# A change to a kernel

A Trainium2 kernel in Tile. Each change is traced through the code before it is run; then its result is given, and at the end why.

## The inputs

From the reference program:

~~~python
D_MODEL = 1024
BATCH = 1
SEQ = 2048
DEPTH = 2
DEC_BATCH = 8
DEC_SEQ = 4
PAST_LEN = 4096
PAGE_SIZE = 128
N_A_LAYERS = DEPTH // 2
N_B_LAYERS = DEPTH - N_A_LAYERS
EXPAND = 2
BRANCH_WIDTH = EXPAND * D_MODEL
A_HEADS = 4
A_KEY_WIDTH = D_MODEL // 2
A_HEAD_DK = A_KEY_WIDTH // A_HEADS
A_HEAD_DV = BRANCH_WIDTH // A_HEADS
A_GATE_RANK = 16
A_GATE_NORMALIZER = 16.0
A_CHUNK = 64
A_IN_WIDTH = 2 * A_KEY_WIDTH + 2 * BRANCH_WIDTH + A_GATE_RANK
B_HEAD_DIM = 64
B_HEADS = BRANCH_WIDTH // B_HEAD_DIM
B_KV_HEADS = 4
B_GROUP = B_HEADS // B_KV_HEADS
B_KV_WIDTH = B_KV_HEADS * B_HEAD_DIM
B_IN_WIDTH = 2 * BRANCH_WIDTH
WINDOW = 128
SWA_BLOCK = 128
ROPE_THETA = 10000.0
RMS_EPS = 1e-6
kernel_name = 'yoco_gla_swa_sink_decoder_step'
_drawn_inputs = setup_inputs
def setup_inputs(seed: int = 0) -> dict:
    key = jax.random.key(seed)
    ks = jax.random.split(key, 24)
    def nrm(k, shape, scale):
        return jax.random.normal(k, shape, jnp.float32) * scale
    win_buf = min(WINDOW, PAST_LEN)
    return {
        'x_prompt': nrm(ks[0], (BATCH, SEQ, D_MODEL), 1.0),
        'x_sample': nrm(ks[1], (DEC_BATCH, DEC_SEQ, D_MODEL), 1.0),
        'state_gla': nrm(ks[2], (N_A_LAYERS, DEC_BATCH, A_HEADS, A_HEAD_DK, A_HEAD_DV), 0.5),
        'cache_swa_k': nrm(ks[3], (DEC_BATCH, win_buf, B_KV_HEADS, B_HEAD_DIM), 1.0),
        'cache_swa_v': nrm(ks[4], (DEC_BATCH, win_buf, B_KV_HEADS, B_HEAD_DIM), 1.0),
        'a_norm': 1.0 + nrm(ks[5], (N_A_LAYERS, D_MODEL), 0.02),
        'a_w_in': nrm(ks[6], (N_A_LAYERS, D_MODEL, A_IN_WIDTH), D_MODEL ** -0.5),
        'a_w_gate2': nrm(ks[7], (N_A_LAYERS, A_GATE_RANK, A_KEY_WIDTH), A_GATE_RANK ** -0.5),
        'a_b_gate': nrm(ks[8], (N_A_LAYERS, A_KEY_WIDTH), 0.1),
        'a_out_norm': 1.0 + nrm(ks[9], (N_A_LAYERS, A_HEAD_DV), 0.02),
        'a_w_out': nrm(ks[10], (N_A_LAYERS, BRANCH_WIDTH, D_MODEL), BRANCH_WIDTH ** -0.5),
        'kv_norm': 1.0 + nrm(ks[11], (D_MODEL,), 0.02),
        'w_k': nrm(ks[12], (D_MODEL, B_KV_WIDTH), D_MODEL ** -0.5),
        'w_v': nrm(ks[13], (D_MODEL, B_KV_WIDTH), D_MODEL ** -0.5),
        'k_norm': 1.0 + nrm(ks[14], (B_HEAD_DIM,), 0.02),
        'b_norm': 1.0 + nrm(ks[15], (N_B_LAYERS, D_MODEL), 0.02),
        'b_w_in': nrm(ks[16], (N_B_LAYERS, D_MODEL, B_IN_WIDTH), D_MODEL ** -0.5),
        'b_q_norm': 1.0 + nrm(ks[17], (N_B_LAYERS, B_HEAD_DIM), 0.02),
        'b_sinks': nrm(ks[18], (N_B_LAYERS, B_HEADS), 0.5),
        'b_w_out': nrm(ks[19], (N_B_LAYERS, BRANCH_WIDTH, D_MODEL), BRANCH_WIDTH ** -0.5),
    }
def setup_inputs(seed=0):
    import zlib
    import numpy as np
    out = dict(_drawn_inputs(seed))
    spreads = {}
    factors = {'a_out_norm': 5.524,
     'kv_norm': 2.755,
     'k_norm': 2.936,
     'b_norm': 8.0,
     'b_q_norm': 8.0,
     'b_sinks': 58.857}
    for name, (base, spread) in spreads.items():
        noise = np.random.default_rng([zlib.crc32(name.encode()), seed]).standard_normal(out[name].shape)
        drawn = base * np.exp(spread * noise) if base else spread * noise
        out[name] = __import__('jax').numpy.asarray(drawn.astype(out[name].dtype))
    for name, factor in factors.items():
        out[name] = (out[name] * factor).astype(out[name].dtype)
    return out
~~~

## The kernel

This version passes the check below. Parts that the changes do not touch are left out, as marked.

~~~python
from contextlib import ExitStack
import numpy as np
import concourse.bass as bass
import concourse.tile as tile
from concourse import mybir
from concourse.masks import make_identity
F32 = mybir.dt.float32
F16 = mybir.dt.float16
BF16 = mybir.dt.bfloat16
U8 = mybir.dt.uint8
AF = mybir.ActivationFunctionType
ALU = mybir.AluOpType
# ... lines 13 to 15 left out
P = 128
# ... lines 17 to 19 left out
NBL = 4
KT = D // P
AH, DK, DV = 4, 128, 512
RANK = 16
HD = 64
NKV = 4
# ... lines 26 to 45 left out
NW = 12
# ... lines 47 to 52 left out
PR = (1, 4, 2, 0)
# ... lines 54 to 64 left out
def _body(tc, nc, cp, sb, ps, dr, i, o):
    uniq = [0]
    def nm(s):
        uniq[0] += 1
        return f"{s}_{uniq[0]}"
    def T(tag, shape, dt, bufs=None):
        return sb.tile(shape, dt, tag=tag, name=nm(tag), **({} if bufs is None else {"bufs": bufs}))
# ... lines 72 to 76 left out
    def order(x):
        if pin[0] and pin[1] is not None:
# ... lines 79 to 87 left out
    fixed = [True]
    class Queue:
        def __init__(self, engine):
            self.engine = engine
        def __getattr__(self, name):
            f = getattr(self.engine, name)
            def call(*a, **k):
                x = f(*a, **k)
                return tc.keep_in_program_order(x) if fixed[0] else x
# ... lines 97 to 109 left out
    def gain(t, src, load):
        load(t, src.rearrange("(k p) -> p k", p=P))
        dve.tensor_scalar(t, t, SW, None, ALU.mult)
    gs_a, gs_kv, gs_b = (C(n, [P, KT], F32) for n in ("gsa", "gskv", "gsb"))
    gs_o = C("gso", [P, 4], F32)
    gain(gs_a, i["a_norm"][0], nc.scalar.dma_start)
# ... lines 116 to 123 left out
    def weave(main, fill):
        main, fill = list(main), list(fill)
        done = 0
        for n, f in enumerate(main):
            f()
            upto = len(fill) * (n + 1) // len(main)
            for g in fill[done:upto]:
                g()
            done = upto
        for g in fill[done:]:
            g()
    def run(steps):
        for f in steps:
            f()
    def mix(a, b):
        out = []
        weave([lambda f=f: out.append(f) for f in a], [lambda f=f: out.append(f) for f in b])
        return out
    def behind(steps, n):
        def one(f):
            with tc.high_priority(offset=-n):
                f()
        return [lambda f=f: one(f) for f in steps]
    def rsqrt(ss, n, a, b, k=1, r=None):
        m = T("rs_m", [P, 8], F32, 4)
        r = T("rs_r", [P, 8], F32, 6) if r is None else r
# ... lines 150 to 152 left out
    def split(dst, src, sc=None, eng=dve, put=lambda x: x):
        hi, lo = dst
        if sc is None:
            act(hi, src, AF.Copy)
            eng.tensor_tensor(lo, src, hi, ALU.subtract)
        else:
            put(act(hi, src, AF.Copy, scale=sc))
            dve.scalar_tensor_tensor(lo, src, sc, hi, ALU.mult, ALU.subtract)
    pending = []
    def flush():
        while pending:
            pending.pop(0)()
    class Unit:
        def __init__(self, parts, ncol, gs, kts, groups=0):
            self.ncol, self.t, self.pre, self.groups = ncol, None, None, groups
            self.parts, self.gs, self.kts = parts, gs, list(kts)
        def steps(self):
            if self.pre is not None:
                return [self.fetch]
            return [lambda half=half: self.load(half) for half in range(2)]
        def raw(self, half, raw=None):
            ncol, gs = self.ncol, self.gs
            nk = 512 // ncol
            raw = T("wraw", [P, 512], F32, 3) if raw is None else raw
            for n, (off, w, src) in enumerate(self.parts):
                if self.groups:
                    g, z = self.groups, len(self.parts)
                    to = raw.rearrange("p (g z d) -> p z g d", z=z, g=g)[:, n]
                    sync.dma_start(to, src[half * P : (half + 1) * P].rearrange("p (g d) -> p g d", g=g))
                    continue
                sync.dma_start(
                    raw.rearrange("p (k c) -> p k c", c=ncol)[:, :, off : off + w],
                    src[half * nk * P : (half + 1) * nk * P].rearrange("(k p) c -> p k c", p=P),
                )
            return raw
        def convert(self, half, raw, dst, put=lambda x: x):
            ncol, gs = self.ncol, self.gs
            nk = 512 // ncol
            if gs is None:
                split((dst(0), dst(1)), raw, SW, put=put)
                return
            for n in range(nk):
                d = slice(n * ncol, (n + 1) * ncol)
                k = self.kts[half * nk + n]
                split((dst(0)[:, d], dst(1)[:, d]), raw[:, d], gs[:, k : k + 1], put=put)
        def load(self, half, raw=None):
            if self.t is None:
                self.t = T("W", [P, 2, 1024], F16, NW)
            self.convert(half, self.raw(half) if raw is None else raw, lambda hl: self.t[:, hl, half * 512 : half * 512 + 512])
        def prepare(self):
            uniq[0] += 1
            self.pre = dr.tile([P, 2, 1024], F16, tag=f"pre{uniq[0]}", name=f"pre{uniq[0]}")
            def one(half):
                raw = self.raw(half)
                flush()
                def rest():
                    t = T("pst", [P, 2, 512], F16, 2)
                    self.convert(half, raw, lambda hl: t[:, hl], tc.keep_in_program_order)
                    pool.dma_start(self.pre[:, :, half * 512 : half * 512 + 512], t)
                pending.append(rest)
            return behind([lambda half=half: one(half) for half in range(2)], 200)
        def fetch(self):
            self.t = T("W", [P, 2, 1024], F16, NW)
            sync.dma_start(self.t, self.pre)
        def __call__(self, k, hl, s):
            return self.t.rearrange("p z (k c) -> p z k c", c=self.ncol)[:, hl, k, s]
    ALL = slice(0, None)
    class Cols:
        def __init__(self, w, c0, ncol, gs, ng):
            self.per = 1024 // ncol
            self.units = []
            for u in range(w.shape[0] // P // self.per):
                k0 = u * self.per
                self.units.append(Unit([(0, ncol, w[k0 * P : (k0 + self.per) * P, c0 : c0 + ncol])], ncol, gs, [(k0 + n) % ng for n in range(self.per)]))
        def steps(self):
            return [f for u in self.units for f in u.steps()]
        def prepare(self):
            return [f for u in self.units for f in u.prepare()]
        def __call__(self, kt, hl, s=ALL):
            return self.units[kt // self.per](kt % self.per, hl, s)
        def cols(self, n):
            return [lambda kt, hl, x=x: self(kt, hl, slice(x * P, (x + 1) * P)) for x in range(n)]
    PASSES = ((0, 0), (0, 1), (1, 0))
    def proj_steps(out, lhs, rhs, nk, per=4):
        todo = [(k, n, a, b) for k in range(nk) for n, (a, b) in enumerate(PASSES)]
        box = []
        def step(part):
            if not box:
                box.append(out())
# ... lines 242 to 244 left out
    def norm_T(xh, n, dst, flat=False):
# ... lines 246 to 251 left out
        xt = [T("ogT", [P, D], F16, 2) for _ in range(2)]
        for half in range(2):
            cs = slice(half * 512, half * 512 + 512)
            split((xt[0][:n, cs], xt[1][:n, cs]), xh[half], r[:n, 0:1])
# ... lines 256 to 261 left out
    uT = [T("uT", [P, KT, 2, 512], F16, 4) for _ in range(NBL - 1)] + [None]
# ... lines 263 to 267 left out
    gl = T("gl", [6 * RANK, NBL, 512], F16, 1)
    gls = C("gls", [6 * RANK, SMP], F16)
    def split_wg():
        pool.tensor_tensor(wg_raw, wg_raw, gs_a.unsqueeze(2).to_broadcast([P, KT, RANK]), ALU.mult)
        pool.tensor_copy(wg[:, :, :RANK], wg_raw)
        pool.tensor_tensor(wg[:, :, RANK : 2 * RANK], wg_raw, wg[:, :, :RANK], ALU.subtract)
# ... lines 274 to 278 left out
    def split_w2():
        raw = w2_raw
        act(w2, raw, AF.Copy, scale=SW)
        lo = slice(2 * RANK, 4 * RANK)
        dve.scalar_tensor_tensor(w2[lo], raw[lo], SW, w2[lo], ALU.mult, ALU.subtract)
# ... lines 284 to 287 left out
    def glow(u, n, dst, pg=None):
        if pg is None:
            pg = PT("tr", [P, 512], bufs=2)
            glow_mm(pg, u, slice(0, n))
        act(dst, pg[: 6 * RANK, :n], AF.Copy, scale=DESC * SQ)
        lo = slice(4 * RANK, 6 * RANK)
        dve.scalar_tensor_tensor(dst[lo], pg[lo, :n], DESC * SQ, dst[lo], ALU.mult, ALU.subtract)
    def logs(g, h, n, bt, between=None):
# ... lines 296 to 299 left out
        act(t[:, :n], pz[:, :n], AF.Abs, bias=bgate[:, h : h + 1], scale=sc)
        act(t[:, :n], t[:, :n], AF.Tanh, scale=0.5)
        act(t[:, :n], t[:, :n], AF.Ln, bias=half_b[:, 0:1], scale=0.5)
        z = T("E", [P, 512], F32, 2)
        dve.tensor_scalar(z[:, :n], pz[:, :n], bgate[:, AH + h : AH + h + 1], 0.0, ALU.add, ALU.min)
        if between is not None:
            between()
        dve.scalar_tensor_tensor(z[:, :n], z[:, :n], sc, t[:, :n], ALU.mult, ALU.add)
        act(bt, z[:, :n], AF.Exp, scale=1.0 / 16)
    def decays(g, h, between=None):
        d1, dt = T("bt", [P, 512], F32, 2), T("bt", [P, 512], F32, 2)
        logs(g, h, 512, d1, between)
        out, at = {1: d1}, [0]
        def pair(m):
            k = 512 // m
            two = out[m // 2].rearrange("p (b z) -> p b z", z=2)
            out[m] = dt[:, at[0] : at[0] + k]
            pool.tensor_tensor(out[m], two[:, :, 0], two[:, :, 1], ALU.mult)
            at[0] += k
        steps = [lambda m=m: pair(m) for m in (2, 4, 8, 16, 32, 64, 128)]
        if between is not None:
            return out, steps
        run(steps)
        return out
    class Norm:
        def __init__(self, c, x, tags, side):
            self.c, self.x, self.tags, self.side = c, x, tags, side
        def load(self):
            if self.x is None:
                t = T("W", [P, D], F32, NW)
                self.xh = [t[:, :512], t[:, 512:]]
            else:
                self.xh = [T(tag, [P, 512], F32, 4 if tag in ("v", "sg") else 2) for tag in self.x]
            for half in range(2):
                sync.dma_start(self.xh[half], i["x_prompt"][0, self.c * P : (self.c + 1) * P, half * 512 : half * 512 + 512])
        def square(self):
            ss = T("ss", [P, 3], F32, 4)
            act(T("og", [P, 512], BF16, 1), self.xh[0], AF.Square, accum_out=ss[:, 0:1])
            if self.side:
# ... lines 339 to 343 left out
        def split(self):
            self.xt = [T(tag, [P, D], F16, 2) for tag in self.tags]
            for half in range(2):
                cs = slice(half * 512, half * 512 + 512)
                split((self.xt[0][:, cs], self.xt[1][:, cs]), self.xh[half], self.r[:, 0:1])
        def turn_pe(self):
            self.pt = [PT("o", [P, KT, P], F16, bufs=2) for _ in range(2)]
# ... lines 351 to 353 left out
        def put(self):
            s = slice(self.c * P, self.c * P + P)
            act(uT[0][:, :, 0, s], self.pt[0], AF.Copy)
            dve.tensor_copy(uT[0][:, :, 1, s], self.pt[1])
        def turn(self):
# ... lines 359 to 361 left out
    def u_steps(j):
        def chunk(c):
            if uT[j] is None:
                uT[j] = T("uT", [P, KT, 2, 512], F16, 4)
            t = T("W", [P, D], F32, NW)
# ... lines 367 to 371 left out
    def glow_u(j):
        glow(uT[j], 512, gl[:, j])
    xs_in = i["x_sample"].flatten_outer_dims()
    def us_step():
        t = T("W", [SMP, D], F32, NW)
# ... lines 377 to 382 left out
    def head_weights(h):
        w = HeadW()
        w.qk = [
            Unit([(0, P, w_in[u * 512 : u * 512 + 512, h * P : (h + 1) * P]), (P, P, w_in[u * 512 : u * 512 + 512, 512 + h * P : 512 + (h + 1) * P])], 256, gs_a, range(u * 4, u * 4 + 4))
            for u in range(2)
        ]
        w.q = lambda kt, hl: w.qk[kt // 4](kt % 4, hl, slice(0, P))
        w.k = lambda kt, hl: w.qk[kt // 4](kt % 4, hl, slice(P, 2 * P))
        w.v = Cols(w_in, 1024 + h * DV, 512, gs_a, KT)
        w.g = Cols(w_in, 3072 + h * DV, 512, gs_a, KT)
        return w
    class Blk:
        def __init__(self, h, j, w):
            self.h, self.j, self.w = h, j, w
            self.v, self.sg = {}, {}
        def qk_steps(self):
            out = []
            for w, at in ((self.w.q, 1), (self.w.k, 0)):
                st, box = proj_steps(lambda: PT("pj", [P, 512], bufs=2), w, lambda k, b: uT[self.j][:, k, b, :], KT)
                def fin(at=at, box=box):
                    if at:
                        self.kq = T("KQ", [P, 2, 512], F32, 1)
                    act(self.kq[:, at], box[0], AF.Copy, scale=DESC * SQ)
                out += st + [fin]
            def lg():
                self.dec = decays(gl[:, self.j], self.h)
            if self.h == 0:
                out.insert(2, lambda: glow_u(self.j))
            return out[:4] + [lg] + out[4:]
        def qk_first(self):
            pt = [PT("pj", [P, 512], bufs=2) for _ in range(2)]
            pg = PT("tr", [P, 512], bufs=2)
            def low(c):
                glow_mm(pg, uT[0], slice(c * P, (c + 1) * P))
            def chunk(c, x):
                s = slice(c * P, (c + 1) * P)
                w, t = (self.w.q, self.w.k)[x], pt[x]
                for k in range(KT):
                    for n, (a, b) in enumerate(PASSES):
                        mm(t[:, s], w(k, a), uT[0][:, k, b, s], start=k == 0 and n == 0, stop=k == KT - 1 and n == 2)
                if c == 3:
# ... lines 424 to 435 stand in the diff
            out = []
            for which in which_:
                w = (self.w.v, self.w.g)[which]
                st, box = proj_steps(lambda: PT("pj", [P, 512], bufs=2), lambda k, a: uT[self.j][:, k, a, c * P : (c + 1) * P], w, KT)
                def fin(which=which, box=box):
                    if which == 0:
                        v = T("v", [P, 2, 512], F16, 4)
                        split((v[:, 0], v[:, 1]), box[0], DESC * SQ)
                        self.v[c] = v
                    else:
                        s = T("sg", [P, 512], F32, 4)
                        act(s, box[0], AF.Silu, scale=DESC)
                        self.sg[c] = s
                out += st + [fin]
            return out
        def product(self, tag="E"):
            E = self.E = T(tag, [P, 512], F32, 2)
            dve.tensor_tensor(E, self.kq[:, 1], self.kq[:, 0], ALU.mult)
        def level_steps(self, early=False):
            box = {}
            def diag_2():
                S = self.S = T("S", [P, 512], F32, 1)
                Sv = S.rearrange("p (c t) -> p c t", t=P)
                X = box["X"]
                pd = PT("lev", [P, 512])
                for c in range(4):
                    for a in range(2):
                        mm(pd[:, c : c + 1], X[:, a, c * P : (c + 1) * P], one_h, start=a == 0, stop=a == 1)
                dve.tensor_tensor(Sv, idf.unsqueeze(1).to_broadcast([P, 4, P]), pd[:, :4].unsqueeze(2).to_broadcast([P, 4, P]), ALU.mult)
            def diag_1():
                X = box["X"] = T("X", [P, 2, 512], F16, 2)
                if early:
                    dve.tensor_tensor(self.kq[:, 1], self.kq[:, 1], self.dec[1], ALU.mult)
                    split((X[:, 0], X[:, 1]), self.E, SST / (SQ * SQ))
            def diag():
                self.product()
                diag_1()
                split((box["X"][:, 0], box["X"][:, 1]), self.E, SST / (SQ * SQ))
                diag_2()
                dve.tensor_tensor(self.kq[:, 1], self.kq[:, 1], self.dec[1], ALU.mult)
# ... lines 476 to 478 left out
            def level_1(li, m):
# ... lines 480 to 486 left out
                split((Xv[:, 0], Xv[:, 1]), both)
                d = self.dec[m].rearrange("p (B z) -> p B z", z=2)
# ... lines 489 to 491 left out
            def level_2(li, m):
                S, X = self.S, box.pop(m)
# ... lines 494 to 509 left out
            if early:
                one, two = ([lambda f=f, x=x: f(*x) for x in ls] for f in (level_1, level_2))
                return [diag_1] + one, [diag_2] + two
            return behind([diag] + [lambda x=x: level(*x) for x in ls], -50)
        def decay_steps(self):
            def qe_():
                self.ebl = T("ebl", [P, 4], F32, 2)
                pool.tensor_copy(self.ebl, self.dec[P])
                qe = self.qe = T("qe", [P, 2, 512], F16, NG)
                split((qe[:, 0], qe[:, 1]), self.kq[:, 1])
            def ke_():
                kx = T("X", [P, 2, 512], F16, 2)
                split((kx[:, 0], kx[:, 1]), self.kq[:, 0])
                ke = self.ke = T("ke", [P, 2, 512], F16, NG)
                sync.dma_start(ke.rearrange("p a (c d) -> p (a c) d", d=P), kx.rearrange("p a x -> p (a x)"), transpose=True)
            def sh_():
                Sh = self.Sh = T("Sh", [P, 2, 512], F16, NG)
                split((Sh[:, 0], Sh[:, 1]), self.S, SST / (SQ * SQ))
            return behind([qe_, ke_, sh_], 300)
        def chunk_steps(self, c):
            s = slice(c * P, (c + 1) * P)
            h, j = self.h, self.j
            first = j == 0 and c == 0
            last = j == NBL - 1 and c == 3
            box = {}
            def kv():
# ... lines 536 to 539 left out
                sn = T("st", [P, 512], F32, 2)
                box["old"] = state[0]
                if first:
# ... lines 543 to 546 left out
            def out():
                v = self.v[c]
                po = box["po"] = PT("o", [P, 512], bufs=2)
                for n, (a, b) in enumerate(PASSES):
                    mm(po, self.Sh[:, a, s], v[:, b], start=n == 0, stop=first and n == 2)
                if not first:
# ... lines 553 to 555 left out
            def upd():
                sn = box["sn"]
                if last:
                    fin = T("E", [P, 512], F32, 2)
                    act(fin, sn, AF.Copy, scale=1.0 / (SQ * SQ))
                    sync.dma_start(o["st_p"][0, 0, h], fin)
                else:
                    snh = T("sth", [P, 2, 512], F16, 2)
                    split((snh[:, 0], snh[:, 1]), sn, SST / (SQ * SQ))
# ... lines 565 to 575 left out
    def spill_og(og, dst, h, eng):
        ot = T("ogT", [P, 2, 512], F16, 2)
        split((ot[:, 0], ot[:, 1]), og, eng=eng)
# ... lines 579 to 581 left out
    def spill_halves(og, c, g):
        ot = T("ogT", [P, 2, 512], F16, 2)
        split((ot[:, 0], ot[:, 1]), og, eng=pool)
# ... lines 585 to 587 left out
    def sproj_steps(tiles, nk, act_hi_lo, kts=None, bank=("pj", 2)):
        box = []
        kts = kts or list(range(nk))
        def one(x, w):
            if x % 8 == 0:
                n = min(8, len(tiles) - x)
                box.append(PT(bank[0], [P, 512], bufs=bank[1])[:, : n * 2 * SMP].rearrange("p (x z t) -> p x z t", z=2, t=SMP))
            out = box[x // 8][:, x % 8]
            a_ = act_hi_lo()
            for k in range(nk):
                wide = lambda: mm(out, w(k, 0), a_[:, kts[k]], start=k == 0, stop=k == nk - 1)
                if k == 0:
                    wide()
                mm(out[:, 0, :], w(k, 1), a_[:, kts[k], 0, :], start=False, stop=False)
                if k > 0:
                    wide()
        def total(dst, x0, x1, scale):
            for a in range(x0, x1, 1):
                if a == x0 or a % 8 == 0:
# ... lines 607 to 609 left out
                    act(d, src[:, :, 1], AF.Copy, scale=scale)
                    dve.scalar_tensor_tensor(d, src[:, :, 0], scale, d, ALU.mult, ALU.add)
        return [lambda x=x, w=w: one(x, w) for x, w in enumerate(tiles)], total
    def silu2(g):
        t = T("sq2", [P, 4, SMP], F32, 1)
        act(t, g, AF.Tanh, scale=0.5 * DESC)
        dve.scalar_tensor_tensor(g, t, 1.0, g, ALU.add, ALU.mult)
    ogTs = [None]
    class SampleA:
        def __init__(self, h, w):
            self.h, self.w = h, w
        def proj_steps(self):
            w = self.w
            st, total = sproj_steps([w.q, w.k] + w.v.cols(4) + w.g.cols(4), KT, lambda: uTs)
            def fin():
# ... lines 625 to 629 left out
            if self.h == 0:
                st.append(lambda: glow(uTs, SMP, gls))
            return st + [fin]
        def steps(self):
# ... lines 634 to 637 left out
            def dup3(t, src):
                split((t[:, 0], t[:, 1]), src.unsqueeze(1).to_broadcast([P, 3, SMP]))
                return t
            def diag():
# ... lines 642 to 646 left out
                for m in (2, 4):
                    two = bx["d"][m // 2].rearrange("p (b z) -> p b z", z=2)
                    pool.tensor_tensor(bx["d"][m], two[:, :, 0], two[:, :, 1], ALU.mult)
                qs, ks = self.qkv[:, 0, :], self.qkv[:, 1, :]
                S = bx["S"] = T("S", [96, SMP], F32, 1)
# ... lines 652 to 658 left out
            def level(li, m):
                S = bx["S"]
# ... lines 661 to 663 left out
                E = T("k1", [P, SMP], F32, 2)
# ... lines 665 to 676 left out
            def mid():
                S = bx["S"]
                Sh = bx["Sh"] = T("Sh", [96, SMP], F16, NG)
                act(Sh, S, AF.Copy, scale=SST / (SQ * SQ))
                dve.scalar_tensor_tensor(Sh[32:64], S[32:64], SST / (SQ * SQ), Sh[32:64], ALU.mult, ALU.subtract)
                qe = bx["qe"] = T("qe", [P, 2, SMP], F16, NG)
                split((qe[:, 0], qe[:, 1]), self.qkv[:, 0, :])
            def stack():
# ... lines 685 to 687 left out
                act(vd, self.qkv[:, 2:].unsqueeze(2).to_broadcast([P, 4, 3, SMP]), AF.Copy)
# ... lines 689 to 695 left out
                act(kst, pk, AF.Copy)
                dve.tensor_tensor(kst[32:64], pk[32:64], kst[32:64], ALU.subtract)
                vst = bx["vst"] = T("ke", [96, 512], F16, NG)
                act(vst, pv_, AF.Copy)
                dve.tensor_tensor(vst[64:96], pv_[64:96], vst[64:96], ALU.subtract)
# ... lines 701 to 703 left out
            def seq(b):
# ... lines 705 to 707 left out
                else:
                    if b % 2 == 0:
                        bx["sr"] = T("W", [P, 2, 512], F32, NW)
# ... lines 711 to 713 left out
                split((sh[:, 0], sh[:, 1]), sr, SST)
                ts = slice(b * TS, (b + 1) * TS)
                for x in range(4):
                    vs = slice(x * P, (x + 1) * P)
# ... lines 718 to 723 left out
                act(sr, sr, AF.Copy, scale=bx["d"][4][:, b : b + 1])
# ... lines 725 to 729 left out
            def fin():
# ... lines 731 to 733 left out
                act(ot, po[:, :, 1], AF.Copy)
# ... lines 735 to 750 left out
                split((ogTs[0][:, h * 4 : h * 4 + 4, 0, :], ogTs[0][:, h * 4 : h * 4 + 4, 1, :]), sg)
            return [diag, lambda: level(1, 1), lambda: level(0, 2), mid, stack] + [lambda b=b: seq(b) for b in range(NS)] + [fin]
    def out_w(w, half, gs):
        return Cols(w, half * 512, 512, gs, 4)
    class KV(Cols):
        def __init__(self):
            self.per = 2
            kv = NKV * HD
            rows = [slice(u * 2 * P, (u + 1) * 2 * P) for u in range(KT // 2)]
            self.units = [Unit([(0, kv, i["w_k"][x]), (kv, kv, i["w_v"][x])], 2 * kv, gs_kv, [2 * u, 2 * u + 1], NKV) for u, x in enumerate(rows)]
    kvw = KV()
    class GroupW:
# ... lines 763 to 766 left out
        def steps(self):
            return [f for w in self.kv + [self.q, self.g] for f in w.steps()]
# ... lines 769 to 772 left out
    UP = [4 * (m // 2) + m % 2 for m in range(8)]
    def form_steps(m):
        b, f = {}, {}
        def load():
            two = T("KQ", [P, 2, 512], F32, 1)
            for n, (r, z) in enumerate(((0, 0), (0, 1), (1, 0), (1, 1))):
                t = T("wraw", [P, 512], F32, 3) if n < 2 else two[:, n - 2]
                k = UP[m] + 2 * r
                sync.dma_start(t, i["b_w_out"][0][k * P : (k + 1) * P, z * 512 : z * 512 + 512])
                b[r, z] = t
            f[0], f[3], f[5] = b[0, 0], b[1, 0], b[1, 1]
        def put(n):
            def sub(x, y):
                t = T("sth", [P, 512], F32, 2)
                pool.tensor_tensor(t, x, y, ALU.subtract)
# ... lines 788 to 797 left out
            tags.append(tags.pop(0))
            split((t[:, 0], t[:, 1]), f[n], SWB)
            pool.dma_start(wfd[n][:, m], t)
        return behind([load] + [lambda n=n: put(n) for n in (0, 2, 1, 3, 6, 5, 4)], 200)
    prep = [f for w in gw for f in w.prepare()] + behind([flush], 200) + [f for m in range(8) for f in form_steps(m)]
    def some(n=2):
        out = prep[:n]
        del prep[:n]
        return out
# ... lines 807 to 820 left out
    cur = Blk(0, 0, hw[0])
    qk_low, qk_chunk, qk_gl, qk_dec = cur.qk_first()
    bgate = C("bgate", [P, 2 * AH], F32)
    lvm = T("lvm", [P, 7, 256], U8, 1)
    lvf = T("pst", [P, 7, 64], F32, 2)
    def small():
        pool.dma_start(bgate[:, :AH], i["a_b_gate"][0].rearrange("(h p) -> p h", p=P))
        pool.dma_start(lvf, i["c_lvl"])
    def masks():
        for li in range(7):
            pool.tensor_copy(lvm[:, li].rearrange("p (c t) -> p c t", t=64), lvf[:, li].unsqueeze(1).to_broadcast([P, 4, 64]))
    us = [
        Norm(c, x, tags, False)
        for c, (x, tags) in enumerate(((("st", "sth"), ("ogT", "ogT")), (("st", "sth"), ("ke", "ke")), (("v", "v"), ("qe", "qe")), (("v", "v"), ("Sh", "Sh"))))
    ]
    us += [Norm(4 + c, x, tags, True) for c, (x, tags) in enumerate(((None, ("ogT", "ogT")), (None, ("sth", "sth")), (("sg", "sg"), ("ogT", "ogT")), (("sg", "sg"), ("sth", "sth"))))]
    units = [(u, half) for w in (hw[0].qk, hw[0].v.units, hw[0].g.units) for u in w for half in range(2)]
    raws, free = [], [room[:, x] for x in range(8)]
    def fetch(n=1):
        for _ in range(n):
            u, half = units[len(raws)]
            raws.append(u.raw(half, free.pop(0) if free else None))
    made = [0]
    def ready(n=1):
        for _ in range(n):
            u, half = units[made[0]]
            u.load(half, raws[made[0]])
# ... lines 848 to 853 stand in the diff
    us[1].load()
    fetch(2)
    us[2].load()
    fetch()
    us[3].load()
    fetch(7)
    us[0].square()
    ready()
    us[0].split()
    split_wg()
    us[1].square()
    us[0].turn_pe()
    us[0].put()
    ready(2)
    us[1].split()
    ready()
    fetch(2)
    qk_low(0)
    qk_chunk(0, 0)
    us[1].turn_pe()
    run([lambda n=n: load_w2(n) for n in range(3)])
    us[2].square()
    us[1].put()
    qk_chunk(0, 1)
    run([lambda n=n: load_w2(n) for n in range(3, 6)])
    us[2].split()
    qk_low(1)
    qk_chunk(1, 0)
    us[2].turn_pe()
    us[3].square()
    us[2].put()
    qk_chunk(1, 1)
    small()
    ready()
    us[3].split()
    qk_low(2)
    qk_chunk(2, 0)
# ... lines 891 to 927 stand in the diff
    box_o = {}
    def wo_aside():
        box_o["first"] = T("uT", [P, 4, 8, P], F16, 4)
        t = T("uT", [P, 4, 2, 1024], F16, 4)
        for u in range(4):
            wo1.units[u].t = t[:, u]
    madd = C("madd", [P, 2, P], BF16)
    nsink = C("nsink", [P, NKV * GRP], F32)
    gq = C("gq", [P, 2, HD], F32)
    lvs = C("lvs", [96, 2, 16], U8)
    id3 = C("id3", [96, SMP], F32)
    bm = C("bm", [96, NS], F32)
    onef = T("spp", [P, P], F32, 1)
    smask = C("smask", [P, 2, 160], BF16)
    rts = C("rts", [SMP, 4, HD], F32)
    sel = T("sq1", [GRP, P], F32, 1)
    skT = C("skT", [GRP, NKV], F32)
    sinkr = C("sinkr", [P, NKV], F32)
    held = {}
    def hold(name, shape):
        held[name] = T("pst", shape, F32, 2)
        later(held[name], i["c_" + name])
    def get_1():
        for t, src in ((gs_o, i["a_out_norm"][0]), (gs_kv, i["kv_norm"]), (gs_b, i["b_norm"][0])):
            later(t, src.rearrange("(k p) -> p k", p=P))
        for x_, g in enumerate((i["b_q_norm"][0], i["k_norm"])):
            later(gq[:, x_, :], g.partition_broadcast(P))
        hold("madd", [P, 2, P])
        hold("lvs", [96, 2, 16])
    def use_1():
        for t in (gs_o, gs_kv, gs_b):
            dve.tensor_scalar(t, t, SW, None, ALU.mult)
        dve.tensor_copy(madd, held["madd"])
        dve.tensor_copy(lvs, held["lvs"])
    def get_2():
        later(nsink, i["b_sinks"][0].partition_broadcast(P))
        later(id3, i["c_id3"])
        later(bm, i["c_bm"])
        hold("smask", [P, 2, 160])
        for x_ in range(4):
            later(rts[:, x_, :], i["c_rope_s"][x_ % 2])
        later(sel, i["c_sel"])
        later(skT, i["b_sinks"][0].rearrange("(g r) -> r g", r=GRP))
    def use_2():
# ... lines 972 to 987 left out
    for n, (h, j) in enumerate(blocks):
        nxt = None
        if n + 1 < len(blocks):
            h2, j2 = blocks[n + 1]
            nxt = Blk(h2, j2, hw[h2])
        side = []
        if n == 0:
            side = u_steps(2)
        elif n == 1:
            side = u_steps(3) + [us_step]
        lv = nxt.level_steps() if nxt else []
        last = j == NBL - 1
        late = j == 0 and h > 0
        if n > 0:
            weave(cur.vg_steps(0, (0,) if late else (0, 1)), prev_tail)
        if last:
            samp = SampleA(h, cur.w)
            for f in samp.proj_steps():
                f()
        if nxt and n > 0:
            run(nxt.qk_steps())
        if late:
            weave(cur.vg_steps(0, (1,)), [])
        if last:
            ch = [cur.chunk_steps(c) for c in range(3)]
            weave([f for c in range(1, 4) for f in cur.vg_steps(c, (0,))], ch[0] + lv[:3] + ch[1][:3] + lv[3:5] + ch[2][:3])
            run(hw[h + 1].v.steps() if h + 1 < AH else wo.steps()[4:])
            for c in range(1, 4):
                weave(cur.vg_steps(c, (1,)), (ch[c - 1][3:] if c > 1 else []) + lv[3 + c * 2 : 5 + c * 2])
            for f in ch[2][3:]:
                f()
            run(hw[h + 1].g.steps() if h + 1 < AH else wo1.steps()[8:])
        else:
            for c in range(3):
                if n == len(blocks) - 2:
                    if c == 0:
# ... lines 1024 to 1038 stand in the diff
                        for f in u.steps():
                            f()
            sparts = []
        prev_tail = cur.chunk_steps(3) + (nxt.decay_steps() if nxt else [])
        if j == NBL - 1:
            sparts = samp.steps()
            prev_tail += sparts[:4]
            del sparts[:4]
            if nxt is None:
                prev_tail += sparts
        cur = nxt
    def a_out(c):
        ot, hs = [], []
        def load():
            for q in range(4):
                ot.append(box_o["first"][:, q] if c == 0 else T(("sg", "v")[c % 2], [P, 8, P], F16, 4))
                sync.dma_start(ot[q], ogd[c][:, q % 2, q // 2 * 8 : q // 2 * 8 + 8])
        def fin(half, pp):
            cs = slice(half * 512, half * 512 + 512)
            xr = T("X", [P, 512], F32, 2)
            sync.dma_start(xr, i["x_prompt"][0, c * P : (c + 1) * P, cs])
            h = T(("E", "st")[half], [P, 512], F32, 2)
            dve.scalar_tensor_tensor(h, pp, OSC, xr, ALU.mult, ALU.add)
            sync.dma_start(hd[c][:, cs], h)
            hs.append(h)
            if half == 0:
                return
# ... lines 1066 to 1074 left out
        for half, w in enumerate((wo, wo1)):
            st, box = proj_steps(lambda half=half: PT(("pj", "o")[half], [P, 512], bufs=2), lambda k, a: ot[k // 8 * 2 + a][:, k % 8, :], w, 16)
            out.append(st + [lambda half=half, box=box: fin(half, box[0])])
        return load, out
    def out_sample(tiles, half, finish_s, kts=None, sc=OSC):
        st, total = sproj_steps(tiles, len(kts or range(16)), lambda: ogTs[0], kts, (("lev", "kv")[half], 1))
        def fin():
# ... lines 1082 to 1087 left out
        return st + [fin]
    def a_finish_s(half, pt):
        cs = slice(half * 512, half * 512 + 512)
        xr = T("X", [SMP, 512], F32, 2)
        sync.dma_start(xr, xs_in[:, cs])
        h = T("st", [SMP, 512], F32, 2)
# ... lines 1094 to 1106 left out
    for c in range(lead):
        todo += [aout[c + 1][0]] + mix(aout[c][1][0] + aout[c][1][1], some(few if c else 0))
    weave(prev_tail, todo)
    tags += ["qe", "ke", "Sh"]
    for c in range(lead, tail):
        aout[c + 1][0]()
        weave(aout[c][1][0] + aout[c][1][1], some(each))
        if c == 7:
            late_s = [out_sample(w.cols(4), half, a_finish_s) for half, w in enumerate((wo, wo1))]
            for st in late_s:
                run(st[:-1])
        if c == 10:
            for st in late_s:
                st[-1]()
    def rope_mul(eng, t1, t2, src, ct, st):
# ... lines 1122 to 1125 left out
        eng.tensor_tensor(t2[:, :, :H2], src[:, :, H2:], st[:, :H2].unsqueeze(1).to_broadcast(hs), ALU.mult)
        eng.tensor_tensor(t2[:, :, H2:], src[:, :, :H2], st[:, H2:].unsqueeze(1).to_broadcast(hs), ALU.mult)
# ... lines 1128 to 1131 left out
    ring_kv = T("gl", [P, 3, NV + 1, P], F16, 1)
    rtabs = [None]
    pool.memset(KK[:, :, 1, HD:], 0.0)
    class BBlk:
# ... lines 1136 to 1139 left out
        def steps(self):
            g, c, w = self.g, self.c, self.w
            u = uT[c // 4]
            ts = slice((c % 4) * P, (c % 4 + 1) * P)
# ... lines 1144 to 1170 left out
            def k_norm():
# ... lines 1172 to 1179 left out
                split((V[:, :, 0], V[:, :, 1]), pv, DESC * VB)
# ... lines 1181 to 1188 left out
                if c == NCH - 1:
                    sync.dma_start(o["ckp"][0], t1)
                    vf = T("E", [P, 512], F32, 2)[:, : NKV * HD]
                    act(f3(vf), pv, AF.Copy, scale=DESC)
                    sync.dma_start(o["cvp"][0], f3(vf))
                split((KK[:, :, 0, :HD], KK[:, :, 1, :HD]), t1, eng=pool)
# ... lines 1195 to 1201 left out
            def gate():
                sg = self.sg = T("sg", [P, 512], F32, 4)
                act(sg, gb[0], AF.Tanh, scale=0.5 * DESC)
                dve.scalar_tensor_tensor(sg, sg, 1.0, gb[0], ALU.add, ALU.mult)
            def q_split():
                q1 = h3(self.q1)
                Qs = T("qe", [P, GRP, 2, HD], F16, NG)
                split((Qs[:, :, 0, :], Qs[:, :, 1, :]), q1)
# ... lines 1210 to 1222 left out
        def attend_steps(self):
            g = self.g
            bx = {}
            def scores(hp):
# ... lines 1227 to 1243 left out
                for z in range(2):
                    h = hp * 2 + z
                    act(pm[:, z], pm[:, z], AF.Exp, scale=-1.0, bias=nm_[:, h : h + 1], accum_out=bx["sum"][:, h : h + 1])
                split([t[:, a].rearrange("p h n k -> p h (n k)") for a in range(2)], pm, PB)
                pt = bx["p", hp] = T(("sth", "pst")[hp % 2], [P, 2, 2, nk, P], F16, 2)
                sync.dma_start(pt.rearrange("p a h n q -> p (a h n) q"), t.rearrange("p a h n k -> p (a h n k)"), transpose=True)
            def values(hh):
# ... lines 1251 to 1254 left out
                for h in range(4):
                    out = po[:, hh * 4 + h]
                    for n in range(nk):
                        Vb = ring_kv[:, 2, self.slot + 2 - nk + n]
                        hi, lo = (bx["p", hh * 2 + h // 2][:, a, h % 2, n] for a in range(2))
                        mm(out, hi, Vb[:, :HD], start=n == 0, stop=False)
                        mm(out, hi, Vb[:, HD:], start=False, stop=False)
                        mm(out, lo, Vb[:, :HD], start=False, stop=n == nk - 1)
            def weights():
                es = T("es2", [P, GRP], F32, 2)
                pool.tensor_tensor(es, bx["nm"], nsink[:, g * GRP : (g + 1) * GRP], ALU.subtract)
# ... lines 1266 to 1272 left out
            def first():
                weights()
                values(0)
# ... lines 1276 to 1280 left out
            return [lambda hp=hp: scores(hp) for hp in range(GRP // 2)], [first, last]
    class SampleB:
        def __init__(self, g, w):
            self.g, self.w = g, w
        def proj_steps(self):
            w = self.w
            first = [x for v in w.kv for x in v.cols(NKV)]
            st, total = sproj_steps(w.q.cols(4) + w.g.cols(4) + first, KT, lambda: uTs)
            def fin():
                if first:
# ... lines 1291 to 1299 left out
            return st + [fin]
        def steps(self):
# ... lines 1302 to 1305 left out
            def norm():
# ... lines 1307 to 1315 left out
                act(kv, pkv, AF.Copy)
                qr = bx["qr"] = T("ke", [N, 512], F32, NG)
                act(qr, pq, AF.Copy)
            def square():
# ... lines 1320 to 1329 left out
            def norm_k():
# ... lines 1331 to 1337 left out
                act(kvS[:, 1, g, :], kv[:, HD:], AF.Copy, scale=DESC)
                Vn = bx["Vn"] = T("sV", [P, 2, HD], F16, 1)
                pool.memset(Vn, 0.0)
                split((Vn[:N, 0], Vn[:N, 1]), kv[:, HD:], DESC * VB)
                KK = bx["KK"] = T("sKK", [N, 2, HD], F16, 1)
                split((KK[:, 0], KK[:, 1]), kr, eng=pool)
# ... lines 1344 to 1350 left out
            def split_q():
                q1 = bx["q1"]
                Qh = bx["Qh"] = T("ke", [N, GRP, 2, HD], F16, NG)
                act(Qh[:, :, 0, :], h3(q1), AF.Copy)
                dve.tensor_copy(Qh[:, :, 1, :], Qh[:, :, 0, :])
                QL = bx["QLs"] = T("Sh", [N, GRP, HD], F16, NG)
                pool.tensor_tensor(QL, h3(q1), Qh[:, :, 0, :], ALU.subtract)
            def norm_2():
# ... lines 1359 to 1367 left out
                act(Q1, pQ[:, :GRP].rearrange("p r (b t) -> p b r t", t=TS), AF.Copy)
# ... lines 1369 to 1376 left out
            def cache():
                kc = T("st", [P, NS, HD], F32, 2)
                sync.dma_start(kc, i["cache_swa_k"][:, :, g, :].rearrange("b j d -> j b d"))
                vc = T("st", [P, NS, HD], F32, 2)
                sync.dma_start(vc, i["cache_swa_v"][:, :, g, :].rearrange("b j d -> j b d"))
                KC = bx["KC"] = T("ke", [P, NS, 2, HD], F16, NG)
                split((KC[:, :, 0], KC[:, :, 1]), kc, eng=pool)
                VC = bx["VC"] = T("ke", [P, NS, 2, HD], F16, NG)
                act(vc, vc, AF.Copy, scale=VB)
                split((VC[:, :, 0], VC[:, :, 1]), vc, eng=pool)
            def cache_2():
# ... lines 1388 to 1392 left out
                act(Kc, pKc, AF.Copy)
            def att(tq):
# ... lines 1395 to 1403 left out
                bs = slice(tq * 4, tq * 4 + 4)
# ... lines 1405 to 1411 left out
                act(sm, sm, AF.Exp, scale=0.125, bias=mx[:, 1:2], accum_out=mx[:, 2:3])
                act(mx[:, 3:4], sk, AF.Exp, scale=0.125, bias=mx[:, 1:2])
# ... lines 1414 to 1416 left out
            def att_2(tq):
# ... lines 1418 to 1422 left out
                act(sp[:, 0], pP[:, 0, :], AF.Copy)
                act(sp[:SMP, 1], pP[:SMP, 1, :], AF.Copy)
                Pc = T("ogT", [P, 2, 2, 4, GRP, TS], F16, 2)
                r4 = lambda t: t.rearrange("p (b r t) -> p b r t", r=GRP, t=TS)
                split((Pc[:, 0, 0], Pc[:, 0, 1]), r4(sp[:, 0]), eng=pool)
                pool.memset(Pc[:, 1], 0.0)
                split((Pc[:SMP, 1, 0], Pc[:SMP, 1, 1]), r4(sp[:SMP, 1]), eng=pool)
                bx["Pc"] = Pc
            def att_3(tq):
# ... lines 1432 to 1443 left out
                tk = slice(tq * 16, tq * 16 + 16)
                dve.scalar_tensor_tensor(of, pO.rearrange("p x b t -> p x (b t)"), 2.0**-22, self.sg[:, :, tk], ALU.mult, ALU.mult)
                split((smo[0][:, g * 4 : g * 4 + 4, 0, tk], smo[0][:, g * 4 : g * 4 + 4, 1, tk]), of)
            return [norm, square, norm_k, norm_q, split_q, norm_2, norm_3, cache, cache_2] + [lambda tq=tq, f=f: f(tq) for tq in range(2) for f in (att, att_2, att_3)]
    aout[NCH - 1][0]()
    weave(aout[tail][1][0] + aout[tail + 1][1][0], some(99))
    run(gw[0].kv[0].steps() + gw[0].q.steps())
    weave(aout[tail][1][1] + aout[tail + 1][1][1], [])
    run(gw[0].g.steps())
# ... lines 1453 to 1460 left out
    def wform_big(n, x, box={}):
# ... lines 1462 to 1464 left out
        ks = slice(2 * x, 2 * x + 2)
        sync.dma_start(box[n][:, ks], wfd[n][:, ks])
    def wform(n, x, ts={}):
        t = ts[n, x] = T("W", [P, 2, 2, 512], F16, NW)
# ... lines 1469 to 1475 left out
    turn = {"raw": 0, "form": 0, "temp": 0}
    def ring(kind, tags_, shape, dt):
        tag = tags_[turn[kind] % len(tags_)]
        turn[kind] += 1
        return T(tag, shape, dt, BUFS.get(tag, 2))
    class Pair:
        def __init__(self, p):
            self.p, self.r, self.l = p, {}, {}
        def load(self, x):
            first = (("og", "lvm"), (), ("bt", "bt"), ("S", "qe"))[x]
            if self.p == 0 and not first:
                t = T("KQ", [P, 2, 8, P], F16, 1)
                ts = [t[:, 0], t[:, 1]]
            else:
                ts = [T(tag, [P, 8, P], F16, BUFS.get(tag, 2)) if self.p == 0 else ring("raw", RAW, [P, 8, P], F16) for tag in first or "ab"]
            self.fetch(x, ts)
            self.r[x] = ts
            if x != 2:
                self.l.setdefault({0: 0, 1: 1, 3: 6}[x], ts)
        def fetch(self, x, ts):
            for hl in range(2):
                sync.dma_start(ts[hl], ogd2[2 * self.p + x // 2][:, hl, x % 2])
        def sums(self):
            v2 = lambda t: t.rearrange("p k t -> p (k t)")
            a = {}
            def whole(x, z):
# ... lines 1502 to 1506 left out
                hi, lo = (v2(q)[:, z * 512 : z * 512 + 512] for q in self.r[x])
# ... lines 1508 to 1514 left out
            def one(z):
# ... lines 1516 to 1519 left out
            def two(z):
# ... lines 1521 to 1543 left out
        def steps(self, n):
# ... lines 1545 to 1554 left out
            def fin():
# ... lines 1556 to 1586 left out
    def s_out(half):
        cols = [slice(z * P, (z + 1) * P) for z in range(4)]
        right = [k + 2 for k in UP]
        fs, kts = ((0, 2, 5), UP + UP + right) if half else ((0, 3), UP + right)
        return out_sample([lambda k, hl, z=z: wf[fs[k // 8]](k % 8, hl, z) for z in cols], half, b_finish_s, kts, OSCB)
    for t in range(-3, NKV * NCH):
# ... lines 1593 to 1610 left out
        for x in ORDER:
            if x == "f":
                seen += 1
                upto = len(fill) * seen // nf
# ... lines 1615 to 1650 left out
    for p_ in range(NCH // 2):
        more = []
        if p_ + 1 < NCH // 2:
            nxt = pairs[p_ + 1]
            ld, sm = [lambda x=x, nxt=nxt: nxt.load(x) for x in (2, 3, 0, 1)], nxt.sums()
            more = ld[:2] + sm[:2] + ld[2:3] + sm[2:6]
        weave([f for n in range((3, 2, 0)[min(p_, 2)], 7) for f in pairs[p_].steps(n)], more)
# ... lines 1658 to 1672 left out
    half = HD // 2
# ... lines 1674 to 1738 left out
~~~

## The check

Each version is built for the chip and then run in the instruction-level simulator with its race detector on. The run must end, and the outputs must be finite and agree with the reference within bounds. A version can fail by a data race, a semaphore race, a deadlock, NaN or inf, wrong values, a read of memory that it has not written, or a refusal by the build. The simulator fills memory that was never written with NaN and refuses most reads of bytes that still belong to an earlier tile. Tile gives a tile its slot at its first write; tiles of one tag take their slots in the order in which the code first writes them, while other ready work may be reordered; a deadlock over slots is found when the kernel is built.

## Change 1, to the kernel above

~~~diff
--- before.py
+++ after.py
@@ -424,12 +424,10 @@
                     if x == 0:
                         self.kq = T("KQ", [P, 2, 512], F32, 1)
                     dve.tensor_scalar(self.kq[:, 1 - x], t, DESC * SQ, None, ALU.mult)
-            def first():
-                self.product("st")
             def fin():
                 glow(uT[0], 512, gl[:, 0], pg)
-            def dec():
-                self.dec, steps = decays(gl[:, 0], self.h, first)
+            def dec(between):
+                self.dec, steps = decays(gl[:, 0], self.h, between)
                 return steps
             return low, chunk, fin, dec
         def vg_steps(self, c, which_=(0, 1)):
@@ -848,6 +846,21 @@
             if made[0] < 8:
                 free.append(raws[made[0]])
             made[0] += 1
+    lows = []
+    def ready_hi(n=1):
+        for _ in range(n):
+            u, half = units[made[0]]
+            raw, k, d = raws[made[0]], u.kts[half], slice(half * 512, half * 512 + 512)
+            if u.t is None:
+                u.t = T("W", [P, 2, 1024], F16, NW)
+            g = gs_a[:, k : k + 1]
+            act(u.t[:, 0, d], raw, AF.Copy, scale=g)
+            lows.append((u.t[:, 1, d], raw, g, u.t[:, 0, d]))
+            made[0] += 1
+    def ready_lo(n=1):
+        for _ in range(n):
+            to, raw, g, hi = lows.pop(0)
+            dve.scalar_tensor_tensor(to, raw, g, hi, ALU.mult, ALU.subtract)
     pin[0] = True
     us[0].load()
     fetch()
@@ -891,37 +904,47 @@
     us[3].turn_pe()
     ready()
     us[3].put()
-    qk_chunk(2, 1)
-    for n in (3, 2, 2):
-        ready(2)
-        fetch(n)
     split_w2()
     dve.tensor_scalar(bgate[:, AH:], bgate[:, :AH], SQ * SW, None, ALU.mult)
-    us[4].load()
-    us[5].load()
+    qk_chunk(2, 1)
+    ready(2)
+    fetch(6)
     qk_low(3)
     qk_gl()
     masks()
-    ready(1)
     qk_chunk(3, 0)
-    qk_chunk(3, 1)
-    dec = qk_dec()
+    ready_hi(4)
+    ready_lo(2)
+    fetch(1)
+    us[4].load()
+    us[5].load()
     us[6].load()
     us[7].load()
+    qk_chunk(3, 1)
+    def between():
+        ready_lo()
+        ready_hi()
+    dec = qk_dec(between)
+    ready_lo()
+    cur.product("st")
+    ready_lo()
     one, two = cur.level_steps(True)
     dec_ = cur.decay_steps()
-    chain = [[one[0], dec[0], one[1], dec[1]]]
+    main = [f for c in range(4) for f in cur.vg_steps(c, (0,))] + cur.vg_steps(0, (1,))
+    def rest():
+        run(main[31:34])
+    chain = [[one[0], dec[0], one[1], dec[1], ready, ready]]
     for n in range(2, 8):
-        chain.append([two[n - 2], one[n]] + dec[n : n + 1] + [ready] + [x.square for x in us[n + 2 : n + 3] if n < 6])
-    chain.append([two[6], dec_[0], ready, two[7], dec_[1], dec_[2]] + [f for x in us[4:] for f in (x.split, x.turn)])
-    main = [f for c in range(4) for f in cur.vg_steps(c, (0,))] + cur.vg_steps(0, (1,))
+        chain.append([two[n - 2], one[n]] + dec[n : n + 1] + [ready] * (n < 7) + [x.square for x in us[n + 2 : n + 3] if n < 6])
+    chain.append([two[6], dec_[0], rest, two[7], dec_[1], dec_[2]] + [f for x in us[4:] for f in (x.split, x.turn)])
     gone = 0
     for n, fs in enumerate(chain):
         upto = 7 + 3 * n if n else 4
-        run(main[gone:upto])
+        fin = main[upto - 1 : upto] if n == 7 else []
+        run(main[gone : upto - len(fin)])
         gone = upto
-        run(fs)
-    run(main[gone:])
+        run(fs + fin)
+    run(main[-1:])
     pin[0] = False
     fixed[0] = False
     wo, wo1 = (out_w(i["a_w_out"][0], half, gs_o) for half in range(2))
@@ -1024,15 +1047,17 @@
                         wo_aside()
                     more = (wo1.steps()[:8] + wo.steps()[:4])[c * 4 : c * 4 + 4]
                 else:
-                    more = side[c * 2 : c * 2 + 2] if n == 1 or n + c == 0 else some(PR[j]) if n else []
+                    more = side[c * 2 : c * 2 + 2] if n < 2 else some(PR[j])
                 at = (0, 3, 6, 8) if n else (0, 0, 4, 8)
                 weave(cur.vg_steps(c + 1, (0, 1) if n else (1,)), mix(cur.chunk_steps(c) + lv[at[c] : at[c + 1]], sparts[(0,3,7)[c]:(3,7,99)[c]]) + more)
-                if n < 3 and c == 1:
-                    (get_1, get_2, use_2)[n]()
-                if n == 1 and c == 0:
-                    use_1()
-                if n == 0 and c == 0:
-                    weave(nxt.qk_steps(), side[2:])
+                if n + c == 0:
+                    run(nxt.qk_steps())
+                if c == 1 and n < 3:
+                    fixed[0] = True
+                    (get_1, use_1, use_2)[n]()
+                    fixed[0] = False
+                if c == 2 and n == 1:
+                    get_2()
                 if j == NBL - 2 and h + 1 < AH and c == 0:
                     hw[h + 1] = head_weights(h + 1)
                     for u in hw[h + 1].qk:
~~~

### Trace

1. The diff in order.
 - `qk_first`: inner `first` is dropped, and `dec` takes a `between` callable.
 - New `ready_hi`/`ready_lo`: tag `W`, the `raws` buffers, `gs_a`, the counter `made`, the list `lows`.
 - Warm-up: `split_w2`, the `bgate` scaling, the `fetch`/`ready` calls and the `us[4..7]` loads are re-ordered (`W`, `sg`, `wraw`, `room`). `cur.product("st")` moves out.
 - Chain: two `ready` go into entry 0, none into n=7. `rest` runs `main[31:34]`, the last V `fin` is delayed, and the tail becomes `run(main[-1:])` (PSUM tag `pj`, tags `v`, `sg`).
 - Block loop: `side` is spread over c. `get_1`, `use_1`, `get_2`, `use_2` move, with `fixed[0]` set around three of them (tag `pst`).

2. Weight conversion count. `units` holds 2 qk, 4 v and 4 g units with two halves each, so 20. Before the hunk, `ready` has run 1+2+1+1 times, and the context `ready()` after `us[3].turn_pe()` makes 6. New: `ready(2)` gives 8, `ready_hi(4)` gives 12, `between` gives 13, entry 0 gives 15, and n=2..6 gives 20. Every half is converted once.

3. Does `lows` balance? `ready_hi(4)` leaves 4 and `ready_lo(2)` leaves 2. In `between`, `ready_lo` leaves 1 and `ready_hi` makes 2. Two further `ready_lo()` calls leave 0. Five pushed, five popped, never from an empty list.

4. Are the `ready_hi` indices right? It handles halves 8 to 12: v units 2 and 3, then the first half of g unit 0. All have `ncol` 512, so `nk` is 1 and `convert` would use `self.kts[half]`, which is `u.kts[half]`. The destination slice `half * 512 : half * 512 + 512` matches `load`. The scale is a [P,1] operand, and the ScalarE page allows per-partition scale pointers. The low part reads `u.t[:, 0, d]`, written by the `act` just before. It closes.

5. Fetches. Through the earlier code 1+2+1+7+2 = 13, then 6 and 1 make 20. `free` starts with 8, so units 8, 9 and 10 take the three `wraw` slots. Four returns by `ready` come before `fetch(2)`, leaving 2 free. Readies 5 to 8 bring that to 6, and `fetch(6)` takes exactly those. The last `fetch(1)` asks for a fourth `wraw`. Unit 8's raw has its last reader in the first pop of `ready_lo(2)`, which stands before it. No slot cycle.

6. Tag `W`. Ten units plus `us[4]` and `us[5]` make 12 = `NW`. Later `u_steps` tiles wait on `us[4].split` and `us[5].split`, which the last chain entry contains. Tag `sg`: `us[6]` and `us[7]` hold all four slots until their splits. The gate `fin` is `main[-1]` and stands after the whole chain, so its `T("sg", ...)` finds a slot.

7. Product. `cur.product("st")` reads `kq` after `qk_chunk(3, 1)` and before `diag_1` multiplies `self.kq[:, 1]` by `dec[1]`. `diag_1` runs first from `one[0]` in the chain, so E exists and holds the undecayed product.

8. How long is `main`? `proj_steps` builds `todo` with 8 × 3 = 24 entries at `per=4`. The slicing lines are left out, but the printed constants agree with six steps of four: six plus `fin` is 7 per projection. The diff treats `main[27]` as the fourth V `fin`, and 4 × 7 = 28. With the gate projection the list has 35 entries: 28..33 are gate matmuls and 34 is its `fin`.

9. Which entries run? The chain has 1 + 6 + 1 = 8 entries, n = 0..7.
 - n=0: `upto` 4, runs 0..3.
 - n=1: `upto` 10, runs 4..9.
 - n=4: `upto` 19, runs 16..18.
 - n=6: `upto` 25, runs 22..24.
 - n=7: `upto` 28, `fin = main[27:28]`, and `run(main[gone : upto - len(fin)])` runs 25 and 26. Then `run(fs + fin)` runs `rest` (31, 32, 33) and `main[27]`.
 - Tail: `run(main[-1:])` runs 34.

 Are 28, 29 and 30 run elsewhere? The old `run(main[gone:])` covered 28..34. The new text names only 31..33 and 34, and `main` has no other user. Three steps are skipped.

10. What do the skipped steps hold? Gate steps 0..2 are the first 12 `todo` entries: k = 0..3, all three passes. They include (k=0, n=0), the only matmul of the group that should carry `start`. The next executed step is `main[31]`, at k=4. `if not box: box.append(out())` still creates the PSUM tile there, so no index error hides the gap.

11. What does that tile contain at its first matmul? `pj` has two buffers. V chunks 0..3 went through them, chunk 3 is still open (its `fin` is delayed), so the gate tile takes the slot of V chunk 2, already read by its `fin`. The bank therefore holds chunk 2's sums with written bits set by its matmuls. The PSUM page of the Trainium skill says that a matmul without the first flag adds where the bit is set, and that nothing resets the data. So k=4's first matmul reads an earlier tile's bytes and adds to them. The result is half of the gate product plus the V projection of another chunk, and `act(s, box[0], AF.Silu, scale=DESC)` puts it into `sg[0]`. It is finite, so NaN is not the symptom.

12. Could this be harmless? `self.sg[0]` gates the first 128 prompt rows of head 0, and both the missing k=0..3 terms and the foreign sums are of ordinary size. If the accumulating read were let through, the output would be wrong.

13. Block loop. At n=0, `side` gives slices 0:2, 2:4 and 4:6. At n=1, `u_steps(3) + [us_step]` relies on the same six places, so `u_steps(2)` fits. `uT[2]` is complete before `run(nxt.qk_steps())` at n=1. At n=0 `nxt.qk_steps()` needs only `uT[1]`, which comes from `us[4..7]`.

14. `pst`. `get_1` (n=0) takes two slots, `use_1` (n=1, c=1) frees both, `get_2` (n=1, c=2) takes one and `use_2` (n=2) frees it. `use_1` follows its loads and precedes `hold("smask", ...)`. With one slot held, the preparation tiles pass through the other. No cycle is visible. The body of `use_2` is left out.

15. Weighing. The counts of conversions, fetches and slots close. The fault is the gap `main[28:31]`, certain on every schedule. It shows first as an accumulating matmul on PSUM bytes still belonging to V chunk 2's tile, which a checker refusing such reads should stop. If accumulation does not count as a read there, the same fault ends in wrong values. The forecast is the stale read, with wrong values as the close alternative.

Verdict before the run: it reads memory that it has not written, or goes out of bounds (chance of passing: 4 in 100).

### Result

The version read memory that it had not written, or went out of bounds.

~~~text
RuntimeError: Attempt to read data for psum tensor pj_167_1057 (id: 24) accessed memory that's potentially conflicting with
  - pj_142_879 (line 73, 
~~~

## Trying a fix

Steps 9 to 11 found it: `main[28:31]` never runs. The likely reader `pj_167_1057` is the gate tile, adding onto bytes of `pj_142_879`, likely V chunk 2; the message is cut after "line 73,". `rest` must start at 28, restoring the start matmul before entries 31 to 33.

~~~diff
--- before.py
+++ after.py
@@ -933,5 +933,5 @@
     main = [f for c in range(4) for f in cur.vg_steps(c, (0,))] + cur.vg_steps(0, (1,))
     def rest():
-        run(main[31:34])
+        run(main[28:34])
     chain = [[one[0], dec[0], one[1], dec[1], ready, ready]]
     for n in range(2, 8):
~~~

The chain now covers 0 to 26, then 28 to 33, 27 and finally 34, each once. The gate tile can take V chunk 2's slot because `main[20]` has read it, while chunk 3 keeps the other until 27. All 20 weight halves are ready by n=6. The remaining risk is a second fault hidden by this early stop, in left-out pinning code or in the moved `get_2` and `use_2`; the printed counts make a pass likely. Chance of passing: 86 in 100.

The patched version passed the check.

The run confirms that the patched version passes the simulator's check; it was not run on a chip. Starting `rest` at 28 cures the fault, adds only the three skipped steps with their own dependencies, and gives up no part of the change. No other printed slice leaves a gap. The forecast's "moved `get_2` and `use_2`" is half false: `get_2` moved from c=1 to c=2 at n=1, but `use_2` still runs at n=2, c=1. No run tested any single hunk alone.

## Why change 1 failed

Unless the written bits are cleared or its region is set to 0.0 first, an accumulation group in a bank that holds an earlier tile's sums with those bits set must begin with a matmul that carries the first flag. By the PSUM page of the Trainium skill, a matmul without it adds where the written bit is set, so on a chip `sg[0]` would be finite and wrong (not run). Before the change, `run(main[gone:])` protected these lines: it ran whatever the chain had left, 28 to 34, with no index written by hand.

The trace in hindsight. The forecast was right. Step 9 decided it by listing the entries each trip runs; steps 10 and 11 carried the gap to an accumulating matmul on an earlier tile's bytes. Recounted: 20 conversions, 20 fetches, five pushes and pops of `lows`, 8 chain entries, 35 entries in `main`, 3 skipped. Step 1 lists `get_1` and `use_2` among the calls that move; both keep their n and c, and only `use_1` and `get_2` move.

Steps 8 to 10 rest on the left-out slicing and start flag in `proj_steps`. Step 13 rests on the unprinted length of `u_steps`, step 14 partly on the unprinted body of `use_2`. The result settles the doubt in step 15: the simulator counts accumulation as a read. The patched version leaves the conversions, fetches and block loop unchanged, so its pass answers the doubts of steps 2 to 7, 13 and 14 for the simulator.

To carry over. When a change splits a list of steps into hand-written slices, write out the indices each slice runs and check that they cover the list once, in an order that the steps' dependencies allow. A gap that includes the matmul with an accumulation group's first flag makes the next one add onto an earlier tile's PSUM data wherever the written bits are still set.
